# Rework of the adaLN modulation sums and gate-row broadcasts: PE transposes with VectorE reductions in place of matmuls against ones and a diagonal product

A Trainium2 kernel in raw Bass, reviewed for correctness before it was run.

## The reference

~~~python
import jax, jax.numpy as jnp
from jax import lax
import numpy as np
D_MODEL = 1024
BATCH = 1
SEQ = 1024
DEPTH = 1
D_MIX = D_MODEL
C_CONV = D_MIX // 2
V_HEAD = 64
N_HEADS = (D_MIX - C_CONV) // V_HEAD
QK_NOPE = 64
QK_ROPE = 32
QK_HEAD = QK_NOPE + QK_ROPE
Q_LORA = D_MODEL // 4
KV_LORA = D_MODEL // 8
CONV_K = 31
CONV_PAD = CONV_K // 2
D_FF = 256 * ((8 * D_MODEL // 3 + 255) // 256)
N_MOD = 9
W_IN_COLS = 2 * C_CONV + Q_LORA + KV_LORA + QK_ROPE
ROPE_THETA = 10000.0
Q_BLOCK = 128
EPS = 1e-6
kernel_name = "hybrid_conv_mla_macaron_adaln_encoder"
def _rms(x):
    xf = x.astype(jnp.float32)
    return (xf * lax.rsqrt(jnp.mean(xf * xf, axis=-1, keepdims=True) + EPS)).astype(x.dtype)
def _layernorm(x, g, b):
    xf = x.astype(jnp.float32)
    mu = jnp.mean(xf, axis=-1, keepdims=True)
    var = jnp.mean(jnp.square(xf - mu), axis=-1, keepdims=True)
    return ((xf - mu) * lax.rsqrt(var + 1e-5)).astype(x.dtype) * g + b
def _modulate(x, shift, scale):
    return _rms(x) * (1 + scale[:, None, :]) + shift[:, None, :]
def _swiglu(x, w_gate, w_up, w_down):
    return (jax.nn.silu(x @ w_gate) * (x @ w_up)) @ w_down
def _rope(x, cos, sin):
    half = x.shape[-1] // 2
    x1, x2 = x[..., :half], x[..., half:]
    return jnp.concatenate([x1 * cos - x2 * sin, x2 * cos + x1 * sin], axis=-1)
def _attention(q, k, v):
    B, S, H, Dq = q.shape
    nb = S // Q_BLOCK
    qb = q.reshape(B, nb, Q_BLOCK, H, Dq).transpose(1, 0, 2, 3, 4)
    scale = Dq ** -0.5
    def one_block(qblk):
        s = jnp.einsum('bqhd,bkhd->bhqk', qblk, k, preferred_element_type=jnp.float32) * scale
        p = jax.nn.softmax(s, axis=-1).astype(v.dtype)
        return jnp.einsum('bhqk,bkhd->bqhd', p, v)
    o = lax.map(one_block, qb)
    return o.transpose(1, 0, 2, 3, 4).reshape(B, S, H * v.shape[-1])
def setup_inputs(seed: int = 0) -> dict:
    key = jax.random.key(seed)
    ks = jax.random.split(key, 24)
    def w(k, shape, fan_in):
        return jax.random.normal(k, shape, jnp.float32) * (fan_in ** -0.5)
    def gain(k, shape):
        return 1.0 + 0.01 * jax.random.normal(k, shape, jnp.float32)
    def bias(k, shape):
        return 0.01 * jax.random.normal(k, shape, jnp.float32)
    L = DEPTH
    return {
        "x": jax.random.normal(ks[0], (BATCH, SEQ, D_MODEL), jnp.float32),
        "c": jax.random.normal(ks[1], (BATCH, D_MODEL), jnp.float32),
        "positions": jnp.broadcast_to(jnp.arange(SEQ, dtype=jnp.int32), (BATCH, SEQ)),
        "w_ada": w(ks[2], (L, D_MODEL, N_MOD * D_MODEL), D_MODEL),
        "b_ada": bias(ks[3], (L, N_MOD * D_MODEL)),
        "ffn1_wg": w(ks[4], (L, D_MODEL, D_FF), D_MODEL),
        "ffn1_wu": w(ks[5], (L, D_MODEL, D_FF), D_MODEL),
        "ffn1_wd": w(ks[6], (L, D_FF, D_MODEL), D_FF),
        "w_in": w(ks[7], (L, D_MODEL, W_IN_COLS), D_MODEL),
        "g_q_lat": gain(ks[8], (L, Q_LORA)),
        "g_kv_lat": gain(ks[9], (L, KV_LORA)),
        "w_q_up": w(ks[10], (L, Q_LORA, N_HEADS * QK_HEAD), Q_LORA),
        "w_kv_up": w(ks[11], (L, KV_LORA, N_HEADS * (QK_NOPE + V_HEAD)), KV_LORA),
        "g_q_head": gain(ks[12], (L, QK_HEAD)),
        "g_k_head": gain(ks[13], (L, QK_HEAD)),
        "conv_w": w(ks[14], (L, CONV_K, 1, C_CONV), CONV_K),
        "conv_b": bias(ks[15], (L, C_CONV)),
        "g_conv_ln": gain(ks[16], (L, C_CONV)),
        "b_conv_ln": bias(ks[17], (L, C_CONV)),
        "w_out": w(ks[18], (L, D_MIX, D_MODEL), D_MIX),
        "ffn2_wg": w(ks[19], (L, D_MODEL, D_FF), D_MODEL),
        "ffn2_wu": w(ks[20], (L, D_MODEL, D_FF), D_MODEL),
        "ffn2_wd": w(ks[21], (L, D_FF, D_MODEL), D_FF),
        "g_final": gain(ks[22], (L, D_MODEL)),
    }
def reference(x, c, positions, w_ada, b_ada, ffn1_wg, ffn1_wu, ffn1_wd, w_in,
              g_q_lat, g_kv_lat, w_q_up, w_kv_up, g_q_head, g_k_head,
              conv_w, conv_b, g_conv_ln, b_conv_ln, w_out,
              ffn2_wg, ffn2_wu, ffn2_wd, g_final):
    B, S, _ = x.shape
    inv_freq = 1.0 / (ROPE_THETA ** (jnp.arange(0, QK_ROPE, 2, dtype=jnp.float32) / QK_ROPE))
    ang = positions.astype(jnp.float32)[..., None] * inv_freq
    cos = jnp.cos(ang)[:, :, None, :].astype(x.dtype)
    sin = jnp.sin(ang)[:, :, None, :].astype(x.dtype)
    sc = jax.nn.silu(c)
    h = x
    for i in range(DEPTH):
        mod = sc @ w_ada[i] + b_ada[i]
        (sh1, s1, g1, shm, smx, gm, sh2, s2, g2) = jnp.split(mod, N_MOD, axis=-1)
        h = h + 0.5 * g1[:, None, :] * _swiglu(_modulate(h, sh1, s1), ffn1_wg[i], ffn1_wu[i], ffn1_wd[i])
        n = _modulate(h, shm, smx)
        z = n @ w_in[i]
        o1 = 2 * C_CONV
        o2 = o1 + Q_LORA
        o3 = o2 + KV_LORA
        u, cq, ckv, kr = z[..., :o1], z[..., o1:o2], z[..., o2:o3], z[..., o3:]
        a = u[..., :C_CONV] * jax.nn.sigmoid(u[..., C_CONV:])
        a = lax.conv_general_dilated(a, conv_w[i], window_strides=(1,),
                                     padding=[(CONV_PAD, CONV_PAD)],
                                     dimension_numbers=('NWC', 'WIO', 'NWC'),
                                     feature_group_count=C_CONV) + conv_b[i]
        a = jax.nn.silu(_layernorm(a, g_conv_ln[i], b_conv_ln[i]))
        q = ((_rms(cq) * g_q_lat[i]) @ w_q_up[i]).reshape(B, S, N_HEADS, QK_HEAD)
        kv = ((_rms(ckv) * g_kv_lat[i]) @ w_kv_up[i]).reshape(B, S, N_HEADS, QK_NOPE + V_HEAD)
        k_nope, v = kv[..., :QK_NOPE], kv[..., QK_NOPE:]
        k_rope = jnp.broadcast_to(kr[:, :, None, :], (B, S, N_HEADS, QK_ROPE))
        k = jnp.concatenate([k_nope, k_rope], axis=-1)
        q = _rms(q) * g_q_head[i]
        k = _rms(k) * g_k_head[i]
        q = jnp.concatenate([q[..., :QK_NOPE], _rope(q[..., QK_NOPE:], cos, sin)], axis=-1)
        k = jnp.concatenate([k[..., :QK_NOPE], _rope(k[..., QK_NOPE:], cos, sin)], axis=-1)
        att = _attention(q, k, v)
        mix = jnp.concatenate([a, att], axis=-1) @ w_out[i]
        h = h + gm[:, None, :] * mix
        h = h + 0.5 * g2[:, None, :] * _swiglu(_modulate(h, sh2, s2), ffn2_wg[i], ffn2_wu[i], ffn2_wd[i])
        h = _rms(h) * g_final[i]
    return h
_drawn_inputs = setup_inputs
def setup_inputs(seed=0):
    import zlib
    import numpy as np
    out = dict(_drawn_inputs(seed))
    spreads = {}
    factors = {'b_ada': 4.855,
     'g_q_lat': 8.0,
     'g_kv_lat': 8.0,
     'g_q_head': 8.0,
     'g_k_head': 8.0,
     'conv_b': 8.0,
     'g_conv_ln': 8.0,
     'b_conv_ln': 8.0,
     'g_final': 5.628}
    for name, (base, spread) in spreads.items():
        noise = np.random.default_rng([zlib.crc32(name.encode()), seed]).standard_normal(out[name].shape)
        drawn = base * np.exp(spread * noise) if base else spread * noise
        out[name] = __import__('jax').numpy.asarray(drawn.astype(out[name].dtype))
    for name, factor in factors.items():
        out[name] = (out[name] * factor).astype(out[name].dtype)
    return out
~~~

## The kernel before

This version passed the check below.

Parts that the change does not touch are left out, as marked.

~~~python
from contextlib import ExitStack
import numpy as np
import concourse.bass as bass
from concourse import mybir
from concourse.alu_op_type import AluOpType as ALU
ACT = mybir.ActivationFunctionType
AX_X = mybir.AxisListType.X
F32 = mybir.dt.float32
F32R = mybir.dt.float32r
I32 = mybir.dt.int32
P = 128
HALF = 512
EPS = 1e-6
HI, LO = 0, 1
PASSES = ((HI, HI), (HI, LO), (LO, HI))
def build(nc, A, out):
    D = A["x"].shape[2]
    S = A["x"].shape[1]
    FF = A["ffn1_wg"].shape[2]
    KC = D // P
    NT = S // P
    NH = S // HALF
    THALF = NT // NH
    CPG = 2
    GROUPS = FF // (CPG * P)
    GW = CPG * P
    CH = A["conv_b"].shape[1]
    CONV_K = A["conv_w"].shape[1]
    QL, KVL = A["g_q_lat"].shape[1], A["g_kv_lat"].shape[1]
    QK = A["g_q_head"].shape[1]
    NHD = A["w_q_up"].shape[2] // QK
    VH = (D - CH) // NHD
    NOPE = A["w_kv_up"].shape[2] // NHD - VH
    ROPE = QK - NOPE
    W_IN_L = QL + KVL + ROPE
    N_MOD = A["w_ada"].shape[2] // D
# ... lines 37 to 45 left out
    CONV_PAD = CONV_K // 2
    INV_FREQ = [float(np.float32(1) / np.float32(np.float32(10000.0) ** np.float32(j / ROPE))) for j in range(0, ROPE, 2)]
    ROUND = 12582912.0
    TWO_PI = (6.28125, 0.0019354820251464844, 2 * np.pi - 6.28125 - 0.0019354820251464844)
    PI_IN = 3.1415925
    with ExitStack() as ctx:
        def sem(name):
            return ctx.enter_context(nc.semaphore(name))
        def region(size, *variants):
            made = []
            for v in variants:
                with ExitStack() as inner:
                    used = 0
                    for name, shape, dt in v:
                        used += int(np.prod(shape[1:])) * 4
                        made.append(inner.enter_context(nc.sbuf_tensor(name, shape, dt)))
                    assert used <= size, (v, used, size)
            ctx.enter_context(nc.sbuf_tensor(f"region_{made[0].name}", [P, size // 4], F32))
            return made
        def sb(name, shape, dt=F32):
            return ctx.enter_context(nc.sbuf_tensor(name, shape, dt))
        KB = 1024
        ident = sb("ident", [P, P])
        ones = sb("ones", [P, P])
        CC = CH // P
        V_BADA, V_C = 0, N_MOD * KC
        V_CB = V_C + KC
        V_LG, V_LB = V_CB + CC, V_CB + 2 * CC
        V_GQ, V_GKV = V_CB + 3 * CC, V_CB + 3 * CC + QL // P
        NV = V_GKV + KVL // P
# ... lines 76 to 83 left out
        NZ = W_IN_L // 2
        ACW = S + CONV_K + 1
        HC = KC // 2
        FORM = [P, 2, HC, HALF]
# ... lines 88 to 104 left out
        X = (xh, xl)
# ... lines 106 to 112 left out
        EX = (E0, E1)
# ... lines 114 to 122 left out
        CZ = (czh, czl)
# ... lines 124 to 128 left out
        BLOCK_KC = ((0, 1), (2, 3, 4), (5, 6, 7))
# ... lines 130 to 139 left out
        cv, trig, base = region(16 * KB, [("cv", [P, CC, S], F32)],
                                    [("trig", [P, 4, NT, ROPE], F32)], [("base", [P, KC, HALF], F32)])
        ada_raw, ada_acc, grow, _r8, third_b, B12, adat, lata, cwr, posr, posf, posc, zz, pp, gm_row = region(
            16 * KB, [("ada_raw", [P, 2, D], F32), ("ada_acc", [P, D], F32), ("grow", [P, D], F32)],
            [("_r8", [P, 2, D], F32), ("third_b", [P, 2, 2, 3 * P], F32)],
            [("B12", FORM, F32R)],
# ... lines 146 to 148 left out
            [("zz", [P, NT, QL + KVL], F32)],
            [("pp", [P, 2, S], F32), ("gm_row", [P, D], F32)])
        tmp = sb("tmp", [P, 2, HALF])
        ps = ctx.enter_context(nc.psum_tensor("ps", [P, 8, HALF], F32))
        MISC = 7
        vec_in = sem("vec_in")
        x_in = [sem(f"x_in{t}") for t in range(NT)]
        ada_in = [sem(f"ada_in{n}") for n in range(2)]
        consts = sem("consts")
        vec_tr = sem("vec_tr")
        vec_ok = sem("vec_ok")
        silu_ok = sem("silu_ok")
        ada01_in = [[sem(f"ada_block{st}_in{half}") for half in range(2)] for st in range(3)]
        first_step, first_sum, first_col = sem("first_step"), sem("first_sum"), sem("first_col")
        acc_used = sem("acc_used")
        col_half = sem("col_half")
        mod_ok = sem("mod_ok")
        ada_step = sem("ada_step")
        row_src = sem("row_src")
        row_mm = sem("row_mm")
        row_ok = sem("row_ok")
        final_out = sem("final_out")
        h_dram = nc.dram_tensor("h_saved_rows", (P, NT, D), F32).ap()
        class Sems:
            pass
        sumsq, mean_sq, rms_inv, scaled = sem("sumsq"), sem("mean_sq"), sem("rms_inv"), sem("scaled")
        turned, modulated, x_hi, x_lo = sem("turned"), sem("modulated"), sem("x_hi"), sem("x_lo")
        class Norm:
            def __init__(self, before, banks, forms):
                self.tiles, self.units = before * NT, before * NH * KC
                self.banks = banks
                self.forms = forms
                self.t_forms = before // 2 * 4 * HC
            def rows(self, t):
# ... lines 183 to 196 left out
        TAIL = 3
        P_OUTS = THALF * (2 + 1 + 2 + 2 + 3 + 2)
        FORMS_1, FIRST_1 = 14 * (GROUPS - 1), 2 * (GROUPS - 1)
        IN_GLU = {"g_in": 32, "u_in": 32, "gu_hi": 8, "gu_lo": 8, "gu_mm": 8, "silu": 8, "mul": 8}
        GATE_UP = ("g_in", "u_in", "gu_hi", "gu_lo", "gu_mm", "silu", "mul")
        IN_A_FFN = {"g_in": 16 * GROUPS, "u_in": 16 * GROUPS, "gu_hi": 4, "gu_lo": 4, "gu_mm": 4, "silu": 4, "mul": 4,
# ... lines 203 to 214 left out
        def ffn_sems(n):
# ... lines 216 to 228 left out
            g.hid = nc.dram_tensor(f"ffn{n}_hidden", (7, GROUPS, P, HALF), F32).ap()
# ... lines 230 to 236 left out
        FINAL = 3 * NT
# ... lines 238 to 242 left out
        U = counts(ffn_sem, IN_A_FFN)
# ... lines 244 to 283 left out
        STEPS = [(0, 0), (0, 1), (1, 0), (1, 1)]
        FIRST_STEPS = [(0, 0), (1, 0), (0, 1), (1, 1)]
# ... lines 286 to 325 left out
        PRODUCTS_OF = 7
        K_P1, K_P2, K_P3, K_P6, K_P7, K_P5, K_P4 = range(PRODUCTS_OF)
        RIGHT = (B11, B21, B22, T2, T3, T1, T4)
        Q11, Q12, Q21, Q22 = range(4)
        FIRST_M = 2
        LAST_M = 2 * GROUPS - 1
        ROW_M = FIRST_M + 7
        RING = 8
        OUTS = ("C11", "U2", "V", "C22", "W", "C12", "C21")
        QUARTERS = ("C11", "C22", "C12", "C21")
        STORED_FROM = {"C11": A11, "C12": S1_, "C21": A12, "C22": A22}
        QUARTER = {"C11": Q11, "C12": Q12, "C21": Q21, "C22": Q22}
# ... lines 338 to 391 left out
        LAST_READ = {K_P2: "C11", K_P6: "U2", K_P7: "V", K_P5: "W", K_P4: "C21", K_P3: "C12"}
        def pe_product(e, f, n, M, k):
            place = product(M, k) - 1
            e.wait_ge(*f.w_lo(place + 1))
            if M == FIRST_M:
# ... lines 397 to 400 left out
                elif k >= K_P6:
                    e.wait_ge(t_lo, n.t_forms + (2 * HC + 2 * (k - K_P6 + 1) if f is fs[0] else 4 * HC))
            elif k == K_P1:
                e.wait_ge(*f.w_first(M - FIRST_M))
# ... lines 405 to 487 left out
        HIDDEN_AT = {A11: HID[:, Q11], A12: HID[:, Q21], S1_: HID[:, Q12], S2_: base[:, 6], S4_: base[:, 7], S3_: base[:, 5],
                     A22: HID[:, Q22]}
        MADE_BY_SUM = {S3_: 1, S1_: 2, S2_: 3, S4_: 4}
        GATED_AS = {A11: "C11", A12: "C21", A22: "C22"}
# ... lines 492 to 498 left out
        DOWN_STEPS = 7 * GROUPS
# ... lines 500 to 645 left out
        RESULTS_AT = {(J_P5, 3): (("C11", 0), ("C11", 1)), (J_P5, 4): (("C11", 2), ("C11", 3)), (J_P5, 5): (("C11*", 0), ("C11*", 1)),
# ... lines 647 to 657 left out
        P_ORDER = tuple(r for at_step in RESULTS_AT.values() for r in at_step if r[0][-1] != "+") + tuple(
            (w, t) for t in range(THALF) for w in ("C21", "C21*"))
        P_ORDER_OF = {r: n + 1 for n, r in enumerate(P_ORDER)}
# ... lines 661 to 686 left out
        def down_bank_free(e, f, j, t):
# ... lines 688 to 690 left out
            elif j == J_P2:
                if t == 0:
                    e.wait_ge(*f.w_out(out_made(LAST_M, "C21")))
                if t == 3:
                    e.wait_ge(mod_ok, N_MOD - 1)
            elif j == J_P5:
                e.wait_ge(*f.p_first(t + 1))
# ... lines 698 to 750 left out
        T_ORDER = (T1, T3, T2, T4)
# ... lines 752 to 772 left out
        BY_FORM = (2, 1, 0, 3)
# ... lines 774 to 807 left out
        def act_modulate(e, n, shift, scale, u):
# ... lines 809 to 812 left out
            e.activation(modulated_at(n, u), ps[:, n.banks[h][i % len(n.banks[h])]], ACT.Identity,
                         bias=modc[:, shift * KC + kc:shift * KC + kc + 1],
                         scale=modc[:, scale * KC + kc:scale * KC + kc + 1]).then_inc(modulated, 1)
        def dve_cut_x(e, n, units):
            for u in units:
# ... lines 818 to 824 left out
        def sp_ada_piece(e, v, kc):
            if v == G1 and kc < 2:
                e.wait_ge(*fs[0].gu_mm(4))
            else:
                e.wait_ge(ada_step, v * KC + kc - 1)
            e.dma_start(ada_raw[:, kc % 2], ada_d[:, kc, v * D:(v + 1) * D]).then_inc(ada_in[kc % 2], 16)
        def dve_ada_piece(e, v, kc, src=None):
# ... lines 832 to 834 left out
            if kc == 0:
                if not isinstance(v, int) or v > SHM:
                    e.wait_ge(mod_ok, v - 1)
                elif v == SHM:
                    e.wait_ge(col_half, 2)
                elif v > 0:
                    e.wait_ge(acc_used, v)
                e.tensor_scalar(ada_acc[:], src, silu_c[:, kc:kc + 1], None, ALU.mult).then_inc(ada_step, 1)
            else:
                e.wait_ge(ada_step, v * KC + kc)
                e.scalar_tensor_tensor(out=ada_acc[:], in0=src, scalar=silu_c[:, kc:kc + 1], in1=ada_acc[:],
                                       op0=ALU.mult, op1=ALU.add).then_inc(ada_step, 1)
        BLOCKS = len(BLOCK_KC)
        FIRST_SMALL = 16 * 7
        REST_BANK = 3
        def acc_of(st):
            return ada_raw[:, st % 2, 0:2 * P * len(BLOCK_KC[st])]
        def dve_block_step(e, st, c):
# ... lines 853 to 864 left out
            if n == BLOCKS * KC - 1:
                ins.then_inc(ada_step, 2 * KC)
            else:
                ins.then_inc(first_step, 1)
        def pe_block_sum(e, st):
            if st < BLOCKS - 1:
                e.wait_ge(first_step, (st + 1) * KC)
            else:
                e.wait_ge(ada_step, 2 * KC)
            for v in range(2):
                for j, kc in enumerate(BLOCK_KC[st]):
                    at = (v * len(BLOCK_KC[st]) + j) * P
                    col = v * KC + kc
                    mm = e.matmul(ps[:, MISC, col:col + 1], acc_of(st)[:, at:at + P], ones[:, 0:1], start=True, stop=True)
            if st < BLOCKS - 1:
                mm.then_inc(first_sum, 1)
            else:
                mm.then_inc(acc_used, 2)
        def dve_block_column(e, st):
            if st < BLOCKS - 1:
                e.wait_ge(first_sum, st + 1)
            else:
                e.wait_ge(acc_used, 2)
            kcs = slice(BLOCK_KC[st][0], BLOCK_KC[st][-1] + 1)
            of_block = [x[:, 0:2 * KC].rearrange("p (v k) -> p v k", k=KC)[:, :, kcs] for x in (modc, ps[:, MISC], vect)]
            ins = e.tensor_tensor(*of_block, ALU.add)
            if st < BLOCKS - 1:
                ins.then_inc(first_col, 1)
            else:
                ins.then_inc(mod_ok, 2)
        def pe_gate1_half(e, h):
            if h == 0:
                e.wait_ge(ada_step, G1 * KC + KC)
                e.wait_ge(mod_ok, 2)
            else:
                e.wait_ge(col_half, h)
            e.matmul(ps[:, MISC], ones[:], ada_acc[:, h * HALF:(h + 1) * HALF], start=True, stop=True).then_inc(acc_used, 1)
        def pe_ada_sum(e, v):
            e.wait_ge(ada_step, v * KC + KC)
            if v == SHM:
                e.wait_ge(col_half, 2)
            else:
                e.wait_ge(mod_ok, v - 1)
            for j in range(KC):
                mm = e.matmul(ps[:, MISC, j:j + 1], ada_acc[:, j * P:(j + 1) * P], ones[:, 0:1], start=True, stop=True)
            mm.then_inc(acc_used, 2)
        def dve_ada_column(e, v):
            e.wait_ge(acc_used, 2 * v)
            cols = slice(v * KC, (v + 1) * KC)
            e.tensor_tensor(modc[:, cols], ps[:, MISC, 0:KC], vect[:, cols], ALU.add).then_inc(mod_ok, 1)
        def dve_gate1_row(e, h):
            e.wait_ge(acc_used, 2 * G1 + h - 1)
            half = grow[:, h * HALF:(h + 1) * HALF]
            e.tensor_tensor(half, ps[:, MISC], half, ALU.add).then_inc(col_half, 1)
        def dve_row_diag(e, v, row=grow):
            e.tensor_tensor(row[:].rearrange("p (k j) -> p k j", k=KC), ident[:].unsqueeze(1).broadcast_to([P, KC, P]),
                            modc[:, v * KC:(v + 1) * KC].unsqueeze(2).broadcast_to([P, KC, P]), ALU.mult).then_inc(row_src, 1)
        ROW_BANKS = (MISC, 4)
        def pe_row(e, r, row=grow):
            e.wait_ge(row_src, r + 1)
            for h in range(2):
                mm = e.matmul(ps[:, ROW_BANKS[h]], ones[:], row[:, h * HALF:(h + 1) * HALF], start=True, stop=True)
            mm.then_inc(row_mm, 1)
        def dve_row_copy(e, r, row=grow):
            e.wait_ge(row_mm, r + 1)
            for h in range(2):
                e.tensor_copy(row[:, h * HALF:(h + 1) * HALF], ps[:, ROW_BANKS[h]]).then_inc(row_ok, 1)
        def dve_half_row(e, f):
            e.tensor_scalar(grow[:], grow[:], 0.5, None, ALU.mult).then_inc(f.row_half.sem, 1)
        def ada_of(f, g):
            v = G1 + g - 2
            return v if f is fs[0] and 2 <= g and v < N_MOD else None
        def made_in(f, g):
            return ada_of(f, g - 1)
        def sp_load_rows(e, rows, tiles):
            for t in tiles:
                e.dma_start(H[:, t], rows[:, t]).then_inc(x_in[t], 16)
        def sp_ffn(e, f, w, rows):
            e.wait_ge(*f.gu_lo(2 * CPG))
            e.dma_start(rawg[:], w[0][:, :, GW:2 * GW]).then_inc(f.g_in.sem, 16)
            if f is fs[0]:
                e.dma_start(rawu[:], w[1][:, :, GW:2 * GW]).then_inc(f.u_in.sem, 16)
            for s, form in enumerate((A11, A12)):
# ... lines 948 to 954 left out
            if f is fs[0]:
                e.wait_ge(*f.gu_mm(4))
                e.dma_start(grow[:], A["b_ada"][:, G1 * D:(G1 + 1) * D].broadcast_to([P, D])).then_inc(g1_in, 16)
            else:
                e.wait_ge(t_lo, 8 * HC)
# ... lines 960 to 990 left out
        LAST_STORES = {4: (A22,), 6: (S3_, S1_), 7: (S2_, A12), 8: (S4_,)}
# ... lines 992 to 1042 left out
        def act_start(e, f, n):
# ... lines 1044 to 1056 left out
            def block(st):
                if st < BLOCKS - 1:
                    e.wait_ge(first_col, st + 1)
                else:
                    e.wait_ge(mod_ok, 2)
                units(BLOCK_KC[st])
            square(0)
# ... lines 1064 to 1095 left out
        def dve_start(e, f, n):
# ... lines 1097 to 1109 left out
            e.wait_ge(vec_tr, 2)
            e.tensor_copy(vect[:, V_CB:NV], ps[:, REST_BANK, V_CB:NV]).then_inc(vec_ok, 1)
            e.wait_ge(small_in, FIRST_SMALL)
            e.tensor_scalar(gains[0:QK, 0:1], gains[0:QK, 0:1], float(QK) ** -0.5, None, ALU.mult).then_inc(vec_ok, 1)
# ... lines 1114 to 1161 left out
        def pe_start(e, f, n):
# ... lines 1163 to 1181 left out
            def turn_second(i):
                if i == HC - 1:
                    e.wait_ge(mod_ok, 2)
                elif i < HC:
                    e.wait_ge(modulated, n.units + KC - 2 + i)
# ... lines 1187 to 1241 left out
            dve_hidden(e, f, 2)
            dve_left_lo(e, f, FIRST_M, K_P1)
            dve_left_lo(e, f, FIRST_M, K_P2)
            for p in (2, 3):
                dve_t(e, n, p)
            dve_left_lo(e, f, FIRST_M, K_P3)
            dve_hidden(e, f, 3)
            for p in (2, 3):
                dve_lo_t(e, n, p)
            for k in range(K_P6, PRODUCTS_OF):
                dve_left_lo(e, f, FIRST_M, k)
        def dve_ffn(e, f, n):
            (dve_start_group if f is fs[0] else dve_first_group)(e, f, n)
            for M in range(FIRST_M, LAST_M + 1):
                g, m = divmod(M, 2)
                pieces = {(0, 3): (0,), (0, 4): (1,), (0, 5): (2,), (0, 6): (3,), (1, 0): (4,), (1, 1): (5,), (1, 2): (6,),
                          (1, 3): (7,)} if ada_of(f, g) is not None else {}
                for k in range(PRODUCTS_OF):
                    made = made_in(f, g) if m == 0 and k in (1, 2, 3) else None
                    if made == G1 and k < 3:
                        if k == 1:
                            e.wait_ge(g1_in, 16)
                        dve_gate1_row(e, k - 1)
                        if k == 2:
                            e.wait_ge(col_half, 2)
                            dve_half_row(e, f)
                    elif made not in (None, G1) and k == 3:
                        dve_ada_column(e, made)
                    if f is fs[1] and M == ROW_M:
                        if k == 0:
                            dve_row_diag(e, G2)
                        elif k == 2:
                            dve_row_copy(e, 1)
                            e.wait_ge(row_ok, 4)
                            dve_half_row(e, f)
                    if k == 0 and M > FIRST_M:
                        dve_out(e, f, M - 1, "C21")
                    for what in ((), (), ("C11",), (), ("U2",), ("V",), ("C22", "W", "C12"))[k]:
                        dve_out(e, f, M, what)
                    if M < LAST_M:
                        dve_left_lo(e, f, M + 1, k)
                    elif k >= 4:
                        dve_cut(e, f, k - 4)
                    for kc in pieces.get((m, k), ()):
                        dve_ada_piece(e, ada_of(f, g), kc)
            dve_out(e, f, LAST_M, "C21")
            e.wait_ge(*f.row_half(1))
        def pool_ffn(e, f, n):
            if f is fs[1]:
                pool_sums(e, f, n, FIRST_M)
            for M in range(FIRST_M, LAST_M + 1):
                if M < LAST_M:
                    pool_sums(e, f, n, M + 1)
                if M == FIRST_M:
                    pool_hidden_sums(e, f, n, 0, (0, 1))
                elif M % 2 == 0:
                    pool_gated(e, f, M - 1, "C21")
                    pool_hidden_sums(e, f, n, M // 2 - 1, (0, 1))
                else:
                    pool_gated(e, f, M, "C11")
                    pool_gated(e, f, M, "C22")
                    pool_gated(e, f, M, "C12")
            pool_hidden_sums(e, f, n, GROUPS - 1, (0,))
            pool_gated(e, f, LAST_M, "C21")
            pool_hidden_sums(e, f, n, GROUPS - 1, (1,))
        def pe_ffn(e, f, n):
            for M in range(FIRST_M, LAST_M + 1):
                g, m = divmod(M, 2)
                made = made_in(f, g)
                for k in range(PRODUCTS_OF):
                    if f is fs[1] and M == ROW_M and product_bank(M, k) == ROW_BANKS[1]:
                        e.wait_ge(row_ok, 4)
                    pe_product(e, f, n, M, k)
                    if m == 0 and k < 2 and made == G1:
                        pe_gate1_half(e, k)
                    elif (m, k) == (0, 1) and made is not None:
                        pe_ada_sum(e, made)
                    if f is fs[1] and M == ROW_M and k == 1:
                        e.wait_ge(*f.w_out(out_made(ROW_M - 1, "V")))
                        pe_row(e, 1)
        NU = 2 * NH
        TURNS = NHD // 2
        AUG = QK + 1
        def at(i, m):
            return (i + m // NU, m % NU)
        def pe_max(e, i, m, p, start=False):
            i, m = at(i, m)
            hp, h = divmod(m, NH)
            t = h * THALF + p
            if start:
                if p < 2:
                    e.wait_ge((qk_hi, qk_lo)[p], 3 - p)
            elif p == 0:
                e.wait_ge(qk_lo, i * 8 + (hp * 4 + 3 + h))
            if not start:
# ... lines 1337 to 1339 left out
            for b in range(NH):
                mm = e.matmul(ps[:, b + (2 * (p % 2) if start else 0)], qkT[0:QK, hp, 0, HI, t * P:(t + 1) * P],
                              qkT[0:QK, hp, 1, HI, b * HALF:(b + 1) * HALF], start=True, stop=True)
            mm.then_inc(max_mm, 1)
        def dve_max(e, i, m, p, start=False):
            i, m = at(i, m)
            e.wait_ge(max_mm, i * 16 + (m * 4 + p + 1))
            b = 2 * (p % 2) if start else 0
            e.tensor_reduce(negmax[:, m % 2, p:p + 1], ps[:, b:b + NH].rearrange("p b k -> p (b k)"), AX_X, ALU.max,
                            negate=True).then_inc(s_max, 1)
        def pe_max_row(e, i, m, first=False):
            i, m = at(i, m)
# ... lines 1352 to 1361 left out
        def act_max(e, i, m):
            i, m = at(i, m)
            hp, h = divmod(m, NH)
            e.wait_ge(m_row, i * 4 + (m + 1))
            e.activation(qkT[QK:AUG, hp, 0, HI, h * HALF:(h + 1) * HALF], ps[0:1, MISC], ACT.Copy).then_inc(m_ok, 1)
        def pe_scores(e, i, m, p):
            hp, h = divmod(m, NH)
# ... lines 1369 to 1396 left out
        def act_pv_copy(e, i, m):
            e.wait_ge(pv_mm, i * 4 + m)
            if not (isinstance(i, int) and i == 0 and m == 1):
                e.wait_ge(pv_out, i * 4 + (m - 1))
            e.activation(grow[:, 0:HALF], ps[:, 6], ACT.Copy).then_inc(pv_copied, 1)
        def dve_pv_recip(e, i, m, third):
            if third == 0:
                e.wait_ge(pv_copied, i * 4 + m)
            a, b = ((0, 192), (192, 352), (352, HALF))[third]
            e.reciprocal(grow[0:VH, HALF + a:HALF + b], grow[VH:2 * VH, a:b]).then_inc(pv_rec, 1)
        def dve_pv_scale(e, i, m):
            hp, h = (m - 1) % NU // NH, (m - 1) % NH
            chunk = i if m >= 1 else i - 1
            e.wait_ge(pv_rec, i * 12 + 3 * m)
            dst = att[hp * VH:(hp + 1) * VH, bass.ds(chunk, 1), h * HALF:(h + 1) * HALF].rearrange("p a q -> p (a q)")
            e.tensor_tensor(dst, grow[0:VH, 0:HALF], grow[0:VH, HALF:D], ALU.mult).then_inc(pv_out, 1)
        def act_v(e, i, hp, first=False):
            hd = i * 2 + hp
# ... lines 1415 to 1418 left out
        FIRST_HEAD = (0, 2, 1, 3)
        FIRST_BANKS = (3, 2, MISC, 6)
# ... lines 1421 to 1449 left out
        LATE = NT - 3
# ... lines 1451 to 1494 left out
        CT = TURNS - 1
        TT = (CONV_K - 1) // CT
        PRODUCTS = ((2, 1, 2, 1), (0, 1, 2, 1))
# ... lines 1498 to 1515 left out
        DTT = 4
        DT = CONV_K - DTT * CT
# ... lines 1518 to 1534 left out
        def pe_ln_mean(e, h):
# ... lines 1536 to 1539 left out
            else:
                e.wait_ge(ln_mean, CC)
            e.matmul(ps[:, MISC], ones[:], pp[:, 0, h * HALF:(h + 1) * HALF], start=True, stop=True).then_inc(ln_mm, 1)
        def dve_ln_mean(e, h):
            e.wait_ge(ln_mm, h + 1)
# ... lines 1545 to 1557 left out
        def dve_ln_var(e):
            e.wait_ge(ln_mm, 3)
            e.tensor_scalar(stat[:, 0:NT], ps[:, MISC, 0:NT], 1.0 / CH, 1e-5, ALU.mult, ALU.add).then_inc(ln_dve, 1)
        def dve_ln_diag(e):
            e.wait_ge(ln_pool, 7)
            e.tensor_tensor(pp[:, 1].rearrange("p (k j) -> p k j", k=NT), ident[:].unsqueeze(1).broadcast_to([P, NT, P]),
                            stat[:, NT:2 * NT].unsqueeze(2).broadcast_to([P, NT, P]), ALU.mult).then_inc(ln_dve, 1)
        def pe_ln_rstd(e):
            e.wait_ge(ln_dve, 2)
# ... lines 1567 to 1574 left out
        def act_ln_swish(e):
            for c in range(CC):
                e.wait_ge(ln_dve, 3 + c)
                e.activation(cv[:, c], cv[:, c], ACT.Silu, bias=vect[:, V_LB + c:V_LB + c + 1],
                             scale=vect[:, V_LG + c:V_LG + c + 1]).then_inc(ln_act, 1)
        WO_HI_AT = {(1, 3): (0,), (2, 0): (1,), (2, 2): (2,), (3, 0): (3, 4), (3, 1): (5,)}
        WO_LO_AT = {(1, 3): (0,), (2, 0): (1,), (2, 2): (2,), (3, 0): (3,), (3, 1): (4,), (3, 2): (5,)}
        def pool_wo_scale(e, c):
            e.wait_ge(wo_in[c % 2], 16 * (c // 2 + 1))
            e.tensor_tensor(wor[:, c % 2], wor[:, c % 2], gm_row[:], ALU.mult).then_inc(wo_scaled, 1)
        def act_wo_hi(e, c):
            e.wait_ge(wo_scaled, c + 1)
# ... lines 1587 to 1608 left out
        MB = 3
        block = ctx.enter_context(nc.Block())
        @block.sync
        def _(e):
# ... lines 1613 to 1653 left out
            e.wait_ge(*fs[0].cut_lo(2 * DOWN_STEPS))
            e.wait_ge(mod_ok, N_MOD - 1)
            e.dma_start(lata[:], win_d[:, :, 2 * CH:2 * CH + NZ]).then_inc(lat_in[0], 16)
            e.dma_start(cwr[0:CONV_K, :], A["conv_w"][0].rearrange("k a c -> k (a c)")).then_inc(small_in, 16)
# ... lines 1658 to 1663 left out
            for m, g in enumerate(("g_q_head", "g_k_head")):
                e.dma_start(grot[:, m], A[g][:, NOPE:QK].broadcast_to([P, ROPE])).then_inc(grot_in, 16)
            e.wait_ge(*U.gu_lo(2 * 2 * CPG))
            e.dma_start(wqr[:, :, 0:NHD * QK], A["w_q_up"][0].rearrange("(k p) n -> p k n", p=P)).then_inc(up_in[0], 16)
# ... lines 1668 to 1689 left out
            def final_row(n):
                if n == 6 * GROUPS:
                    e.wait_ge(*f.cut_lo(2 * 5 * GROUPS))
                    e.dma_start(gfin, A["g_final"].broadcast_to([P, D])).then_inc(gfin_in, 16)
            sp_down(e, f, ffn_w[1], h_dram, final_row)
            for t in range(NT):
# ... lines 1696 to 1699 left out
        def _(e):
            e.memset(gains[:], 1.0)
            e.memset(vec[:], 0.0).then_inc(consts, 1)
            e.memset(ident[:], 0.0).then_inc(consts, 1)
            e.wait_ge(consts, 2)
            e.affine_select(out=ident[:], in_=ident[:], compare_op=ALU.not_equal, fill=1.0, base=0,
                            pattern=[[-1, P]], channel_multiplier=1).then_inc(consts, 1)
            e.memset(ones[:], 1.0).then_inc(consts, 1)
            e.memset(mhalf[:], -0.5).then_inc(consts, 1)
            e.wait_ge(consts, 5)
# ... lines 1710 to 1758 left out
        def _(e):
# ... lines 1760 to 1766 left out
            e.wait_ge(vec_ok, 2)
            e.activation(silu_c[:], vect[:, V_C:V_C + KC], ACT.Silu).then_inc(silu_ok, 1)
            f, n = fs[0], ns[0]
            act_start(e, f, n)
# ... lines 1771 to 1775 left out
            def columns_made(u):
                if u == 0:
                    e.wait_ge(mod_ok, N_MOD + 1)
            def row_ready(t):
                e.wait_ge(*f.added(t + 1))
                act_square(e, n, t)
            def mixer_starts(j, g):
# ... lines 1783 to 1797 left out
                elif j == J_P4 and g >= 7:
                    if g == 7:
                        e.wait_ge(mod_ok, N_MOD + 1)
                    act_modulate(e, n, SHM, SMX, g - 7)
            act_down(e, f, mixer_starts)
# ... lines 1803 to 1886 left out
            for u in range(4):
                act_head_unit(e, 0, 0, u, True)
                if u == 1:
                    e.activation(stat[:, 3 * NT:3 * NT + 1], ones[:, 0:1], ACT.Exp)
            e.activation(qkT[QK:AUG, :, 1, HI], ones[QK:AUG, 0:1].unsqueeze(2).broadcast_to([1, 2, S]), ACT.Copy).then_inc(k_ones, 1)
            for n in products(0, 0, 1):
                act_prod(e, 0, n, True)
# ... lines 1894 to 1954 left out
        def _(e):
            e.wait_ge(vec_tr, 1)
            e.tensor_copy(vect[:, 0:V_CB], ps[:, MISC, 0:V_CB]).then_inc(vec_ok, 2)
            e.wait_ge(vec_ok, 2)
            scale_cols = vect[:, S1 * KC:(S1 + 1) * KC]
# ... lines 1960 to 1964 left out
            dve_ffn(e, f, n)
            e.wait_ge(mod_ok, N_MOD - 1)
            for v in (SMX, S2):
                e.tensor_scalar(modc[:, v * KC:(v + 1) * KC], modc[:, v * KC:(v + 1) * KC], 1.0, None, ALU.add)\
                    .then_inc(mod_ok, 1)
            n = ns[1]
            def mixer_starts(j, g):
# ... lines 1972 to 2009 left out
            RH = ROPE // 2
# ... lines 2011 to 2029 left out
            dve_lo_gu(e, U, 1, 1, 0)
            dve_lo_gu(e, U, 1, 1, 1)
            e.wait_ge(cw_ok, 1)
            e.wait_ge(*U.mul(4))
            e.wait_ge(cs_ok, 1)
            dve_tap0(e, 0, conv)
            dve_tap0(e, 1, conv)
            dve_conv(e, 1, 14)
            glu(4)
            for v in range(6):
                e.wait_ge(z_hi, v + 1)
                c, h = divmod(v, 2)
                tok = slice(h * HALF, (h + 1) * HALF)
                e.tensor_tensor(CZ[LO][:, c, tok], ps[:, 4 + v % 3], CZ[HI][:, c, tok].bitcast(F32), ALU.subtract)\
                    .then_inc(z_lo, 1)
            dve_row_diag(e, GM, gm_row)
            e.wait_ge(up_in[0], 16)
            for c in range(QL // P):
                w = wqr[:, c, 0:NHD * QK]
                e.tensor_scalar(w, w, vect[:, V_GQ + c:V_GQ + c + 1], None, ALU.mult).then_inc(up_scaled, 1)
            e.wait_ge(up_in[1], 16)
            e.tensor_scalar(wkr, wkr, vect[:, V_GKV:V_GKV + 1], None, ALU.mult).then_inc(up_scaled, 1)
            glu(5)
            e.wait_ge(up_hi, 1)
            e.tensor_tensor(wq[:, LO], wqr[:, :, 0:NHD * QK], wq[:, HI].bitcast(F32), ALU.subtract).then_inc(up_lo, 1)
            e.wait_ge(up_hi, 2)
            e.tensor_tensor(wkv[:, LO], wkr, wkv[:, HI].bitcast(F32), ALU.subtract).then_inc(up_lo, 1)
            dve_conv(e, 14, DT)
            glu(6)
            glu(7)
            dve_row_copy(e, 0, gm_row)
            e.wait_ge(*U.mul(8))
            e.memset(vs[:, :, :, VH:2 * VH], 1.0).then_inc(k_ones, 1)
# ... lines 2063 to 2068 left out
            link(e.tensor_tensor(k2, kr[:], kr[:], ALU.mult))
            e.tensor_reduce(krs, k2, AX_X, ALU.add)
            e.wait_ge(grot_in, 32)
            link(e.tensor_tensor(kr[:], kr[:], grot[:, 1:2].broadcast_to([P, NT, ROPE]), ALU.mult))
            cos, sin = cs[:, :, 0:RH], cs[:, :, RH:ROPE]
            part = [rt[:, 2, n].rearrange("p h d -> p (h d)")[:, 0:NT * RH].rearrange("p (t d) -> p t d", t=NT) for n in range(4)]
# ... lines 2075 to 2079 left out
            def rotate_q(t, stage):
# ... lines 2081 to 2084 left out
                if stage == 0:
                    e.tensor_tensor(rot, rot, grot[:, 0:1].broadcast_to([P, NHD, ROPE]), ALU.mult).then_inc(rot_step, 1)
                elif stage == 1:
                    e.wait_ge(rot_step, 3 * t + 1)
# ... lines 2089 to 2094 left out
            for t in range(NT):
# ... lines 2096 to 2103 left out
                e.tensor_reduce(qs[:, t, NHD:2 * NHD], sl[:, NHD * QK:NHD * (QK + NOPE)].rearrange("p (h d) -> p h d", d=NOPE),
                                AX_X, ALU.add).then_inc(qk_sum_t, 1)
                if t < NT - 2:
                    rotate_q(t, 2)
# ... lines 2108 to 2208 left out
        def _(e):
            e.wait_ge(consts, 5)
            e.wait_ge(vec_in, 16 * 2)
            e.transpose(ps[:, MISC, 0:V_CB], vec[0:V_CB], ident[0:V_CB, 0:V_CB]).then_inc(vec_tr, 1)
            e.wait_ge(small_in, FIRST_SMALL)
            e.transpose(ps[:, REST_BANK, 0:NV], vec[0:NV], ident[0:NV, 0:NV]).then_inc(vec_tr, 1)
            e.wait_ge(vec_ok, 2)
            f, n = fs[0], ns[0]
# ... lines 2217 to 2230 left out
            def small_turns():
                e.wait_ge(small_in, FIRST_SMALL + 32)
                e.wait_ge(pos_ok, 1)
                for c in range(CC):
                    e.transpose(ps[:, MISC, 64 + 32 * c:64 + 32 * c + CONV_K], cwr[0:CONV_K, c * P:(c + 1) * P],
                                ident[0:CONV_K, 0:CONV_K])
                e.transpose(ps[:, MISC, 0:NT], posf[:], ident[0:NT, 0:NT]).then_inc(pos_ok, 1)
            pe_gateup(e, U, n, 0, first=True, after={2: small_turns}, bank_free=last_rows_read)
            e.wait_ge(wl_lo, 2)
            for t in range(NT):
# ... lines 2241 to 2246 left out
                                      start=(k == 0), stop=(k == 3 * KC - 1))
                        k += 1
                mm.then_inc(lat_mm, 1)
            def turn_latents():
                e.wait_ge(z_sq, 2 * NT)
                for v in range(6):
                    c, h = divmod(v, 2)
                    if v >= 3:
                        e.wait_ge(z_lo, v - 2)
                    for k in range(THALF):
                        mm = e.transpose(ps[:, 4 + v % 3, k * P:(k + 1) * P], zz[:, h * THALF + k, c * P:(c + 1) * P],
                                         ident[:])
                    mm.then_inc(z_turned, 1)
            pe_gateup(e, U, n, 1, after={0: turn_latents})
            e.wait_ge(z_lo, 6)
            pe_row(e, 0, gm_row)
            e.wait_ge(up_lo, 2)
            e.wait_ge(*U.mul(8))
            for t in range(NT):
                b = 4 * (t % 2)
                if t == 1:
                    e.wait_ge(row_ok, 2)
                if t >= 2:
                    e.wait_ge(up_out, 2 * t - 2)
                tok = slice(t * P, (t + 1) * P)
                for h in range(2):
                    k = 0
                    for c in range(QL // P):
                        for wx, xx in PASSES:
                            e.matmul(ps[:, b + h, 0:NHD // 2 * QK], CZ[xx][:, c, tok],
                                     wq[:, wx, c, h * (NHD // 2 * QK):(h + 1) * (NHD // 2 * QK)], start=(k == 0),
# ... lines 2278 to 2284 left out
            e.wait_ge(up_out, 2 * NT - 2)
            pe_turn_head(e, 0, 0, 0, True)
            pe_turn_head(e, 0, 0, 1, True)
            e.wait_ge(up_out, 2 * NT)
            pe_turn_head(e, 0, 0, 2, True)
# ... lines 2290 to 2346 left out
_INS = ["x", "c", "positions", "w_ada", "b_ada", "ffn1_wg", "ffn1_wu", "ffn1_wd", "w_in", "g_q_lat", "g_kv_lat",
        "w_q_up", "w_kv_up", "g_q_head", "g_k_head", "conv_w", "conv_b", "g_conv_ln", "b_conv_ln", "w_out",
        "ffn2_wg", "ffn2_wu", "ffn2_wd", "g_final"]
def kernel(**inputs):
# ... lines 2351 to 2354 left out
    for name in _INS:
        a = np.ascontiguousarray(inputs[name])
        arrays[f"in_{name}"] = a
        A[name] = nc.dram_tensor(f"in_{name}", a.shape, mybir.dt.from_np(a.dtype), kind="ExternalInput").ap()
    out = nc.dram_tensor("out", inputs["x"].shape, F32, kind="ExternalOutput").ap()
# ... lines 2360 to 2363 left out
~~~

## The change

The column sums of the adaLN accumulator for vectors SHM to G2 move from eight one-column matmuls against `ones` to PE transposes of four 128-column blocks at a time, which VectorE reduces along the free dimension into `modc`. The gate rows GM and G2 are broadcast by transposing a `modc` column repeated 128 times, so the diagonal product `dve_row_diag` and its semaphore `row_src` go away. A new semaphore `ada_half` hands the MISC bank between the two halves. The VectorE schedule moves the next vector's pieces one product later, to follow the later column.

~~~diff
--- before.py
+++ after.py
@@ -163,9 +163,9 @@
         acc_used = sem("acc_used")
         col_half = sem("col_half")
         mod_ok = sem("mod_ok")
         ada_step = sem("ada_step")
-        row_src = sem("row_src")
+        ada_half = sem("ada_half")
         row_mm = sem("row_mm")
         row_ok = sem("row_ok")
         final_out = sem("final_out")
         h_dram = nc.dram_tensor("h_saved_rows", (P, NT, D), F32).ap()
@@ -898,33 +898,40 @@
                 e.wait_ge(mod_ok, 2)
             else:
                 e.wait_ge(col_half, h)
             e.matmul(ps[:, MISC], ones[:], ada_acc[:, h * HALF:(h + 1) * HALF], start=True, stop=True).then_inc(acc_used, 1)
-        def pe_ada_sum(e, v):
-            e.wait_ge(ada_step, v * KC + KC)
-            if v == SHM:
-                e.wait_ge(col_half, 2)
+        def pe_ada_turn(e, v, h):
+            if h == 0:
+                e.wait_ge(ada_step, v * KC + KC)
+                if v == SHM:
+                    e.wait_ge(col_half, 2)
+                else:
+                    e.wait_ge(mod_ok, v - 1)
             else:
-                e.wait_ge(mod_ok, v - 1)
-            for j in range(KC):
-                mm = e.matmul(ps[:, MISC, j:j + 1], ada_acc[:, j * P:(j + 1) * P], ones[:, 0:1], start=True, stop=True)
-            mm.then_inc(acc_used, 2)
+                e.wait_ge(ada_half, 2 * (v - SHM) + 1)
+            for j in range(HC):
+                at = (h * HC + j) * P
+                mm = e.transpose(ps[:, MISC, j * P:(j + 1) * P], ada_acc[:, at:at + P], ident[:])
+            mm.then_inc(acc_used, 1)
+        def dve_ada_sum(e, v, h):
+            e.wait_ge(acc_used, 2 * v - 1 + h)
+            e.tensor_reduce(modc[:, v * KC + h * HC:v * KC + (h + 1) * HC], ps[:, MISC].rearrange("p (j n) -> p j n", j=HC),
+                            AX_X, ALU.add).then_inc(ada_half, 1)
         def dve_ada_column(e, v):
-            e.wait_ge(acc_used, 2 * v)
+            e.wait_ge(ada_half, 2 * (v - SHM) + 2)
             cols = slice(v * KC, (v + 1) * KC)
-            e.tensor_tensor(modc[:, cols], ps[:, MISC, 0:KC], vect[:, cols], ALU.add).then_inc(mod_ok, 1)
+            e.tensor_tensor(modc[:, cols], modc[:, cols], vect[:, cols], ALU.add).then_inc(mod_ok, 1)
         def dve_gate1_row(e, h):
             e.wait_ge(acc_used, 2 * G1 + h - 1)
             half = grow[:, h * HALF:(h + 1) * HALF]
             e.tensor_tensor(half, ps[:, MISC], half, ALU.add).then_inc(col_half, 1)
-        def dve_row_diag(e, v, row=grow):
-            e.tensor_tensor(row[:].rearrange("p (k j) -> p k j", k=KC), ident[:].unsqueeze(1).broadcast_to([P, KC, P]),
-                            modc[:, v * KC:(v + 1) * KC].unsqueeze(2).broadcast_to([P, KC, P]), ALU.mult).then_inc(row_src, 1)
         ROW_BANKS = (MISC, 4)
-        def pe_row(e, r, row=grow):
-            e.wait_ge(row_src, r + 1)
+        def pe_row(e, v):
+            e.wait_ge(mod_ok, N_MOD - 1)
             for h in range(2):
-                mm = e.matmul(ps[:, ROW_BANKS[h]], ones[:], row[:, h * HALF:(h + 1) * HALF], start=True, stop=True)
+                for j in range(HC):
+                    col = v * KC + h * HC + j
+                    mm = e.transpose(ps[:, ROW_BANKS[h], j * P:(j + 1) * P], modc[:, col:col + 1].broadcast_to([P, P]), ident[:])
             mm.then_inc(row_mm, 1)
         def dve_row_copy(e, r, row=grow):
             e.wait_ge(row_mm, r + 1)
             for h in range(2):
@@ -1253,10 +1260,10 @@
         def dve_ffn(e, f, n):
             (dve_start_group if f is fs[0] else dve_first_group)(e, f, n)
             for M in range(FIRST_M, LAST_M + 1):
                 g, m = divmod(M, 2)
-                pieces = {(0, 3): (0,), (0, 4): (1,), (0, 5): (2,), (0, 6): (3,), (1, 0): (4,), (1, 1): (5,), (1, 2): (6,),
-                          (1, 3): (7,)} if ada_of(f, g) is not None else {}
+                pieces = {(0, 4): (0,), (0, 5): (1,), (0, 6): (2,), (1, 0): (3,), (1, 1): (4,), (1, 2): (5,), (1, 3): (6,),
+                          (1, 4): (7,)} if ada_of(f, g) is not None else {}
                 for k in range(PRODUCTS_OF):
                     made = made_in(f, g) if m == 0 and k in (1, 2, 3) else None
                     if made == G1 and k < 3:
                         if k == 1:
@@ -1264,14 +1271,12 @@
                         dve_gate1_row(e, k - 1)
                         if k == 2:
                             e.wait_ge(col_half, 2)
                             dve_half_row(e, f)
-                    elif made not in (None, G1) and k == 3:
-                        dve_ada_column(e, made)
+                    elif made not in (None, G1) and k in (2, 4):
+                        dve_ada_sum(e, made, k // 2 - 1)
                     if f is fs[1] and M == ROW_M:
-                        if k == 0:
-                            dve_row_diag(e, G2)
-                        elif k == 2:
+                        if k == 2:
                             dve_row_copy(e, 1)
                             e.wait_ge(row_ok, 4)
                             dve_half_row(e, f)
                     if k == 0 and M > FIRST_M:
@@ -1281,8 +1286,10 @@
                     if M < LAST_M:
                         dve_left_lo(e, f, M + 1, k)
                     elif k >= 4:
                         dve_cut(e, f, k - 4)
+                    if made not in (None, G1) and k == 4:
+                        dve_ada_column(e, made)
                     for kc in pieces.get((m, k), ()):
                         dve_ada_piece(e, ada_of(f, g), kc)
             dve_out(e, f, LAST_M, "C21")
             e.wait_ge(*f.row_half(1))
@@ -1313,13 +1320,13 @@
                         e.wait_ge(row_ok, 4)
                     pe_product(e, f, n, M, k)
                     if m == 0 and k < 2 and made == G1:
                         pe_gate1_half(e, k)
-                    elif (m, k) == (0, 1) and made is not None:
-                        pe_ada_sum(e, made)
+                    elif m == 0 and k in (1, 3) and made not in (None, G1):
+                        pe_ada_turn(e, made, k // 2)
                     if f is fs[1] and M == ROW_M and k == 1:
                         e.wait_ge(*f.w_out(out_made(ROW_M - 1, "V")))
-                        pe_row(e, 1)
+                        pe_row(e, G2)
         NU = 2 * NH
         TURNS = NHD // 2
         AUG = QK + 1
         def at(i, m):
@@ -2041,9 +2048,8 @@
                 c, h = divmod(v, 2)
                 tok = slice(h * HALF, (h + 1) * HALF)
                 e.tensor_tensor(CZ[LO][:, c, tok], ps[:, 4 + v % 3], CZ[HI][:, c, tok].bitcast(F32), ALU.subtract)\
                     .then_inc(z_lo, 1)
-            dve_row_diag(e, GM, gm_row)
             e.wait_ge(up_in[0], 16)
             for c in range(QL // P):
                 w = wqr[:, c, 0:NHD * QK]
                 e.tensor_scalar(w, w, vect[:, V_GQ + c:V_GQ + c + 1], None, ALU.mult).then_inc(up_scaled, 1)
@@ -2258,9 +2264,9 @@
                                          ident[:])
                     mm.then_inc(z_turned, 1)
             pe_gateup(e, U, n, 1, after={0: turn_latents})
             e.wait_ge(z_lo, 6)
-            pe_row(e, 0, gm_row)
+            pe_row(e, GM)
             e.wait_ge(up_lo, 2)
             e.wait_ge(*U.mul(8))
             for t in range(NT):
                 b = 4 * (t % 2)
~~~

## The check

The check is the build for the chip, then a run in the instruction-level simulator with its race detector on. The run must end, and the outputs must be finite and agree with the reference within bounds. The ways it can end:

A. it passes
B. a data race: two accesses to the same memory (SBUF, PSUM or DRAM) that nothing orders, a PSUM bank conflict among them
C. a semaphore race: a wait that different increments can meet, or an increment or clear that is not ordered with a wait and can change what the wait sees
D. deadlock or hang: instructions wait on each other for ever, whether the build finds the cycle, the simulator stops, or the run times out
E. NaN or inf turns up in an output or on the way
F. wrong values: finite, but they differ from the reference by more than the check allows
G. a read of memory that was never written or still holds another tile's data, or an access out of bounds
H. the build refuses the kernel: no space, an operand or instruction that the hardware rules do not allow, or a check of the builder such as low-precision accumulation
I. the chip stops the program with an error

## The review, before the run

**Constants.** D = 1024 gives KC = 8, HC = 4 and GROUPS = 11, so `LAST_M` = 21. The split order gives G1 = 2, SHM = 3, SMX = 4 and G2 = 8. `ada_of(fs[0], g)` is then g for g in 2..8. `made_in` is g-1 for g in 3..9.

**VectorE emission in `dve_ffn` (least trusted).** The reductions are now emitted under `elif made not in (None, G1) and k in (2, 4)`. The column is emitted under `if made not in (None, G1) and k == 4`. The line that defines `made` was not changed: `made = made_in(f, g) if m == 0 and k in (1, 2, 3) else None`.
- At k = 2, `made` is valid, so `dve_ada_sum(e, made, 0)` is emitted.
- At k = 4, `made` is always None. Neither `dve_ada_sum(e, made, 1)` nor `dve_ada_column` is emitted, for any vector.
- On PE, `made` is computed for every k, so both `pe_ada_turn` halves are emitted. The two engines disagree.

**Trace.**
- The start leaves `mod_ok` = 2 and `ada_step` = 16.
- G1 pieces (g = 2) bring `ada_step` to 24. The gate halves at g = 3 bring `acc_used` to 4 and `col_half` to 2.
- SHM pieces at g = 3 wait on `col_half` 2, which is met. `ada_step` reaches 32.
- At M = 8 (g = 4, `made` = SHM), PE after k = 1 waits for `ada_step` 32 and `col_half` 2, then raises `acc_used` to 5. VectorE at k = 2 waits for 5, reduces and sets `ada_half` = 1. PE after k = 3 waits for `ada_half` 1 and raises `acc_used` to 6. Nothing consumes the 6.
- At k = 4, VectorE reaches `dve_ada_piece(e, 4, 0)`. SMX exceeds SHM, so it runs `e.wait_ge(mod_ok, v - 1)`, which needs 3. `mod_ok` is 2.
- The visible increments of `mod_ok` are the start's +2, `dve_ada_column` (no longer emitted), and the SMX/S2 `+ 1.0` steps. Those last steps sit later in VectorE's own stream, behind a wait for N_MOD - 1 = 8.

VectorE stops there for good. SP's SMX piece kc = 2 needs `ada_step` 33 and never gets it. Weight loads behind it stop, and PE and ScalarE run out of input. The run cannot end.

**Semaphore arithmetic, had both halves been emitted.**
- `dve_ada_sum` waits for `2 * v - 1 + h`, which is 5 and 6 for SHM. This matches PE's +1 per half.
- `ada_half` waits `2 * (v - SHM) + 1` and `+ 2` match two increments per vector.
- The column is emitted before piece 0 at k = 4, so that order would be sound.

**MISC bank.** The second transposes wait on `ada_half`, after the first reduction has read the bank. The next vector's turn would wait on `mod_ok`, behind the column. Products appear to avoid bank 7, since only `ROW_BANKS[1]` has a product guard. No PSUM collision found before the stall.

**`ada_acc` reuse.** PE's reads of G1 finish before `col_half` 2, which SHM's piece 0 awaits. Safe up to the stall.

**Shapes and build rules.** Four [128,128] fp32 transposes fill 512 columns, exactly one bank as the Trainium skill's "PSUM — Partial Sum Buffer" page allows. The reduce goes from [P, 4, 128] in PSUM to [P, 4] in SBUF, fp32 throughout. The kernel already uses fp32 transposes with `ident`.

**Row broadcast.** Transposing `modc[:, col:col+1].broadcast_to([P, P])` gives out[q, p] = modc[p, col], the wanted row in every partition. `row_mm` counts still match `dve_row_copy`: GM is r = 0 and G2 is r = 1. The wait on `mod_ok` N_MOD - 1 covers the columns but is never reached. No visible use of `row_src` remains.

**Numerics.** Reducing 128 fp32 values on VectorE instead of PE changes only rounding. The run does not get far enough for it to matter.

Chances: A 2%, B 1%, C 1%, D 92%, E 0.5%, F 1%, G 0.5%, H 1.5%, I 0.5%.

Forecast: D.

## The result

The version deadlocked.

~~~text
DeadlockException: Deadlock detected!
simulate(): machine quiescent with 33 timeline(s) still parked — deadlock:
  core 0 I-11276: parked on DeviceAcquire { device: Engine { engine: PE, component: WAIT_STAGE }, role: OTHER, parts: DeviceParts { mask: 65535, mode: 0 } }
  core 0 I-11276: parked on SemWait { wait: SyncWait { sync_type: semaphore, id: 152, ant_name: Some("ffn_w_out"), wait_mode: sem_ge_imm, wait_value: Some(48), wait_reg: None }, receive_overhead_ns: 29 }
  core 0 I-11277: parked on DeviceAcquire { device: Engine { engine: PE, component: WAIT_STAGE }, role: OTHER, parts: DeviceParts { mask: 65535, mode: 0 } }
  core 0 I-11278: parked on DeviceAcquire { device: Engine { engine: PE, component: WAIT_STAGE }, role: OTHER, parts: DeviceParts { mask: 65535, mode: 0 } }
  core 0 I-11279: parked on DeviceAcquire { device: Engine { engine: PE, component: WAIT_STAGE }, role: OTHER, parts: DeviceParts { mask: 65535, mode: 0 } }
  core 0 I-11280: parked on DeviceAcquire { device: Engine { engine: PE, component: WAIT_STAGE }, role: OTHER, parts: DeviceParts { mask: 65535, mode: 0 } }
  core 0 I-11281: parked on DeviceAcquire { device: Engine { engine: PE, component: WAIT_STAGE }, role: OTHER, parts: DeviceParts { mask: 65535, mode: 0 } }
  core 0 I-11282: parked on DeviceAcquire { device: Engine { engine: PE, component: WAIT_STAGE }, role: OTHER, parts: DeviceParts { mask: 65535, mode: 0 } }
  core 0 I-11283: parked on DeviceAcquire { device: Engine { engine: PE, component: WAIT_STAGE }, role: OTHER, parts: DeviceParts { mask: 65535, mode: 0 } }
  core 0 I-1409: parked on SemWait { wait: SyncWait { sync_type: semaphore, id: 149, ant_name: Some("ffn_w_lo"), wait_mode: sem_ge_imm, wait_value: Some(55), wait_reg: None }, receive_overhead_ns: 35 }
  core 0 I-1411: parked on DeviceAcquire { device: Engine { engine: Pool, component: WAIT_STAGE }, role: OTHER, parts: DeviceParts { mask: 65535, mode: 0 } }
  core 0 I-184: parked on SemWait { wait: SyncWait { sync_type: semaphore, id: 127, ant_name: Some("ada_step"), wait_mode: sem_ge_imm, wait_value: Some(33), wait_reg: None }, receive_overhead_ns: 0 }
  core 0 I-3085: parked on SemWait { wait: SyncWait { sync_type: semaphore, id: 15
~~~

## The repair

A later version passed the same check. Against the failing version:

~~~diff
--- before.py
+++ after.py
@@ -1258,19 +1258,19 @@
             for k in range(K_P6, PRODUCTS_OF):
                 dve_left_lo(e, f, FIRST_M, k)
         def dve_ffn(e, f, n):
             (dve_start_group if f is fs[0] else dve_first_group)(e, f, n)
             for M in range(FIRST_M, LAST_M + 1):
                 g, m = divmod(M, 2)
                 pieces = {(0, 4): (0,), (0, 5): (1,), (0, 6): (2,), (1, 0): (3,), (1, 1): (4,), (1, 2): (5,), (1, 3): (6,),
                           (1, 4): (7,)} if ada_of(f, g) is not None else {}
                 for k in range(PRODUCTS_OF):
-                    made = made_in(f, g) if m == 0 and k in (1, 2, 3) else None
+                    made = made_in(f, g) if m == 0 and 1 <= k <= 4 else None
                     if made == G1 and k < 3:
                         if k == 1:
                             e.wait_ge(g1_in, 16)
                         dve_gate1_row(e, k - 1)
                         if k == 2:
                             e.wait_ge(col_half, 2)
                             dve_half_row(e, f)
                     elif made not in (None, G1) and k in (2, 4):
                         dve_ada_sum(e, made, k // 2 - 1)
~~~

## Why

**The fault.** The change puts the second half of the sum at k = 4 and moves the column there from k = 3. It leaves alone the line that decides whether a vector is due: `made = made_in(f, g) if m == 0 and k in (1, 2, 3) else None`. At k = 4 `made` is therefore always None. Two emissions depend on it: `dve_ada_sum(e, made, k // 2 - 1)` under `k in (2, 4)`, and `dve_ada_column(e, made)` under `k == 4`. The first half at k = 2 is emitted, but the second half and the column are not, for any vector. `pe_ffn` computes `made = made_in(f, g)` without a limit on k, so PE still issues both turns.

**Order of events on VectorE.**
- After the start and the G1 and SHM pieces, `ada_step` is 16 + 8 + 8 = 32 and `mod_ok` is 2.
- At M = 8 (g = 4, m = 0), SHM is due. Its column should have raised `mod_ok` to 3 at k = 4, before the first SMX piece in the same trip.
- The waiter comes at that point: `dve_ada_piece` with v = 4, kc = 0 runs `e.wait_ge(mod_ok, v - 1)`, which needs 3.
- The only other printed increments of `mod_ok` are the `1.0` additions for SMX and S2. They stand after `dve_ffn` in the same engine's code, behind `e.wait_ge(mod_ok, N_MOD - 1)`. Nothing ahead of the waiter is left to raise the count.

**The message.**
- The wait on `ada_step` for 33 fits SP's piece v = 4, kc = 2, since 4 * 8 + 2 - 1 = 33. The 33rd increment is the one behind VectorE's wait.
- The wait on `ffn_w_lo` for 55 fits too, if each `dve_left_lo` adds one. There are 7 for each of M = 2 to 8, making 49. The trip at M = 8 adds five for M = 9 (k = 0 to 4), making 54. The 55th belongs to k = 5, just past the stop.
- PE's `ffn_w_out` 48 fits the C12 output of M = 8, which VectorE emits at k = 6, if seven outputs count one each from M = 2. The counting functions are left out above, so these last two are readings.

**The repair.** One line changes: the test becomes `1 <= k <= 4`. At k = 4 VectorE now emits the second reduction, which waits for `acc_used` 6, and then the column. `mod_ok` reaches 3 before piece 0. With six columns it reaches 2 + 6 = 8, which is `N_MOD - 1`. G1 is unaffected, because its branch still asks k < 3 and the others exclude it. The line restores missing instructions, so it cures the fault.

The transposes, `ada_half`, the broadcast by `pe_row` and the shifted pieces are unchanged in the passing version, so none of them deadlocks by itself.

**Not settled.** The message is cut off, and VectorE's own wait on `mod_ok` is not in the printed part. It follows from the code and the neighbouring counts.

## On a chip

A chip would hang as well: the columns' increments of `mod_ok` are absent from VectorE's program and the `1.0` additions stand behind its wait, so that wait can never be met. This rests on the code and on the Trainium skill's "Debugging Trainium Hangs", which lists unsatisfiable semaphore waits as a cause of hangs; no chip run is shown.

## The review in hindsight

The review was right in letter and cause. The deciding step was reading the unchanged definition of `made` against the new `k in (2, 4)` and `k == 4`, then comparing it with PE's unlimited `made`. Its count gave the exact SP wait that the tool printed, `ada_step` at 33.

One side remark is only partly borne out: "Weight loads behind it stop, and PE and ScalarE run out of input." Loads that SP issues after its `ada_step` wait do stop, but the printed PE wait is on `ffn_w_out`, which by its name and by the use of `out_made` counts results taken out. The printed part names no wait of ScalarE. The wait on `ffn_w_lo`, I-1409, looks like Pool's, since its number is close to I-1411, which is parked on Pool's wait stage. Both printed waits fit VectorE's stop directly, with no need of the weight loads. The forecast does not depend on it.

## What to carry to other kernels

When a step moves to another loop index, look up every variable in its guard and check that its definition is live at the new index, including lines that the diff shows only as context. Where two engines compute the same guard separately, list for each index what each one emits and compare. Then count the increments actually emitted for a semaphore against the next wait on it: a guard that is silently false can leave a wait with no increment.
